# A change to a kernel

A Trainium2 kernel in raw Bass. Each change is traced through the code before it is run; then its result is given, and at the end why.

## The inputs

From the reference program:

~~~python
D_MODEL = 1024
BATCH = 1
SEQ = 512
DEPTH = 2
MIX_WIDTH = D_MODEL
A_HEADS = 4
A_HEAD_DIM = MIX_WIDTH // 2 // A_HEADS
A_WIDTH = A_HEADS * A_HEAD_DIM
B_HEADS = 4
B_HEAD_DIM = MIX_WIDTH // 2 // B_HEADS
B_WIDTH = B_HEADS * B_HEAD_DIM
IN_AB = A_WIDTH + 2 * B_WIDTH
CONV_WIDTH = 31
POOL_WINDOWS = (2, 4, 8, 16)
C_GROUPS = len(POOL_WINDOWS)
C_GROUP_DIM = D_MODEL // C_GROUPS
D_FF = int(math.ceil((8 * D_MODEL / 3) / 256) * 256)
N_EVEN = (DEPTH + 1) // 2
N_ODD = DEPTH // 2
RMS_EPS = 1e-6
LN_EPS = 1e-5
GRID_W = 64
CTX_LEN = 256
N_MIXERS = 2
BLOCK = 128
WINDOW = 128
HEAD_DIM = 64
A_HEADS_2 = D_MODEL // HEAD_DIM
A_KV_HEADS = max(1, A_HEADS_2 // 8)
B_HEADS_2 = D_MODEL // (2 * HEAD_DIM)
D_FF_2 = 4 * D_MODEL
N_MOD = 6
ROPE_BASE = 10000.0
SUBLN_EPS = 1e-5
NEG_INF = -1e30
DEEPNORM_ALPHA = (2 * DEPTH) ** 0.25
DEEPNORM_BETA = (8 * DEPTH) ** -0.25
N_A_LAYERS = (DEPTH + 1) // 2
N_B_LAYERS = DEPTH // 2
_drawn_inputs = setup_inputs
def setup_inputs(seed=0):
    out = dict(first_inputs(seed))
    for name, value in second_inputs(seed + 1).items():
        if name != "x":
            out[name + "_2"] = value
    return out
def setup_inputs(seed=0):
    import zlib
    import numpy as np
    out = dict(_drawn_inputs(seed))
    spreads = {}
    factors = {'conv_b': 3.7,
     'conv_ln_b': 7.282,
     'ctx_2': 3.409,
     'b_ada_2': 3.13,
     'a_wq_2': 5.403,
     'a_wk_2': 5.316,
     'a_sink_2': 8.0,
     'b_lq1_2': 64.0,
     'b_lk1_2': 64.0,
     'b_lq2_2': 8.0,
     'b_lk2_2': 64.0,
     'b_subln_g_2': 8.0}
    for name, (base, spread) in spreads.items():
        noise = np.random.default_rng([zlib.crc32(name.encode()), seed]).standard_normal(out[name].shape)
        drawn = base * np.exp(spread * noise) if base else spread * noise
        out[name] = __import__('jax').numpy.asarray(drawn.astype(out[name].dtype))
    for name, factor in factors.items():
        out[name] = (out[name] * factor).astype(out[name].dtype)
    return out
~~~

## The kernel

This version passes the check below. Parts that the changes do not touch are left out, as marked.

~~~python
import math
from contextlib import ExitStack
import numpy as np
import concourse.bass as bass
import concourse.mybir as mybir
F32 = mybir.dt.float32
F32R = mybir.dt.float32r
BF16 = mybir.dt.bfloat16
ALU = mybir.AluOpType
ACT = mybir.ActivationFunctionType
AX_X = mybir.AxisListType.X
P = 128
D = 1024
KT = D // P
T = 512
C = 256
TT = T + C
BLK = 2048
HALF = BLK // 2
RING = 3
QT = T // P
NTT = TT // P
DH = 64
HEADS_A = 4
TAPS = 31
PADC = TAPS // 2
UP = T + 2 * PADC
EDGE = 8
# ... lines 29 to 45 left out
SUB_OVER = 2.0 ** 48
Q_TILES = [*range(QT, NTT), *range(QT)]
UNITS = [(g, e, n, h) for g in range(2) for e in range(2) for n in Q_TILES for h in range(4)]
N_UNITS = len(UNITS)
LEAD = 3
TAKE_AT = {first + 2 * h: (g, e, h) for first, g, e in ((15, 0, 1), (33, 1, 0), (63, 1, 1)) for h in range(4)}
KEYS_AT = 28
V_FIRST = 2
# ... lines 54 to 62 stand in the diff
B_WOUT = B_WIN + 6
FF_BLOCKS = 5 * FF_IT + 2
B_FF = [B_WOUT + 4, B_WOUT + 4 + FF_BLOCKS + 1]
B_POOL = B_FF[0] + FF_BLOCKS
B_KV = B_FF[1] + FF_BLOCKS
B_WQA = B_KV + 2
B_WOA = B_WQA + 4
ML_BLOCKS = 2 * ML_IT
# ... lines 71 to 74 left out
N_BLOCKS = B_ML1 + ML_BLOCKS
B_ML = [B_ML0, B_ML1]
def is_ada(b):
    for first in B_FF:
        at = b - first
# ... lines 80 to 86 left out
SPLITS = [0]
# ... lines 88 to 90 left out
ADA_GROUP = 32
# ... lines 92 to 101 left out
N_VEC = _n
def build(nc, ins, out):
    ctx = ExitStack()
    with ctx:
# ... lines 106 to 114 left out
        tiles = {n: KT for n in norms}
# ... lines 116 to 133 left out
        for kind, steps in (("ff", FF_IT), ("ml", ML_IT)):
            pair = (kind + "0", kind + "1")
# ... lines 136 to 147 left out
        def sem(name):
            name = shared.get(name, (name, 0))[0]
            if name not in sems:
                sems[name] = ctx.enter_context(nc.semaphore(name))
            return sems[name]
        def when(name, count):
            return sem(name), count + shared.get(name, (name, 0))[1]
        def block_used(b):
            return when("w_used", 2 * b + 2)
        def z_ready(engine, bank):
            if bank in (4, 7):
                engine.wait_ge(*when("w_used", 2 * B_POOL + (1 if bank == 4 else 2)))
            else:
                engine.wait_ge(*when("map_done", 1 if bank in (0, 2, 6) else 2 if bank in (1, 3) else 3))
        X = sb("X", [P, KT, TT])
        Ahi = sb("Ahi", [P, KT, TT], F32R)
        Ahi_at = nc.sbuf_base - 4 * KT * TT
        Alo = sb("Alo", [P, KT, TT], F32R)
        whi = sb("whi", [P, RING, BLK], F32R)
        raw = sb("raw", [P, RING, BLK])
        wlo = nc.alloc_sbuf_tensor_at("wlo", [P, RING, BLK], F32R, offset=nc.sbuf_base - 4 * RING * BLK)
        tmp = sb("tmp", [P, 4, TT])
# ... lines 170 to 173 left out
        vec = sb("vec", [P, N_VEC])
        ident = sb("ident", [P, P])
        ones = sb("ones", [P, P])
        epsr = sb("epsr", [P, 3])
# ... lines 178 to 187 left out
        ARENA = 16128
        arena = sb("arena", [P, ARENA])
        arena_at = nc.sbuf_base - 4 * ARENA
        def carve(at, *shape):
            n = int(np.prod(shape))
            assert at + n <= ARENA, (at, shape)
# ... lines 194 to 199 left out
        hhi = nc.alloc_sbuf_tensor_at("hhi", [P, 3, 2, TT], F32R, offset=arena_at)
        hlo = nc.alloc_sbuf_tensor_at("hlo", [P, 3, 2, TT], F32R, offset=arena_at + 4 * 6 * TT)
        H_END = 12 * TT
        csil, _ = carve(ARENA - KT * ADA_GROUP, KT, ADA_GROUP)
        halves, HALVES_END = carve(H_END, 2, TT)
        dft, at = carve(0, 2, QT, T)
        upad, at = carve(at, 4, UP)
        conv, at = carve(at, 4, T)
        pf, at = carve(at, 4, T)
        zz, at = carve(at, 2, QT * 256)
        csd, at = carve(at, 256)
# ... lines 211 to 216 stand in the diff
        wins, at = carve(HALVES_END, 4, BANDW)
        eye, at = carve(at, BANDW)
        assert at <= HALVES_END + 4 * T
        ending = nc.alloc_sbuf_tensor_at("ending", [P, 2, 4, 2 * P], F32R, offset=arena_at + 4 * HALVES_END)
        arow, at = carve(HALVES_END + 4 * T, 2, 256)
        band = nc.alloc_sbuf_tensor_at("band", [P, 4, BANDW], F32R, offset=arena_at + 4 * at)
        edge = nc.alloc_sbuf_tensor_at("edge", [P, 4, 2, EDGE], F32R, offset=arena_at + 4 * (at + 4 * BANDW))
        icnt, at = carve(at + 4 * BANDW + 8 * EDGE, 4, 2 * EDGE)
        assert at <= ARENA - KT * ADA_GROUP
        O, O_END = carve(0, KT, TT)
        cosq, at = carve(HALVES_END, T)
        sinq, at = carve(at, T)
        masks, base = carve(at, 2, P)
        swapA = halves[:, :, 0:T]
        vT = tmp[:, 1, :]
        kh, kl = (std_r[:, :], Alo[:, 0, :]), (rstd_r[:, :], Alo[:, 1, :])
        probA = [tmp[:, i, 0:641] for i in (2, 3, 0, 1)]
        ptA0, at = carve(O_END, 5, T)
        assert at <= H_END
        kd, at = carve(base, 2, TT)
        vA, at = carve(at, NTT, P)
# ... lines 238 to 247 left out
        aT, at = carve(O_END, NTT, T)
        assert at <= H_END
        vB, at = carve(H_END, NTT, 256)
        assert at == HALVES_END
        q0 = nc.alloc_sbuf_tensor_at("q0", [P, KT, TT], F32R, offset=arena_at)
        at = base - 2 * P
        k012 = nc.alloc_sbuf_tensor_at("k012", [P, 3, TT], F32R, offset=arena_at + 4 * at)
        q1 = nc.alloc_sbuf_tensor_at("q1", [P, KT, 256], F32R, offset=arena_at + 4 * (at + 3 * TT))
        assert at + 3 * TT + KT * 256 <= ARENA
        qB = (q0[:, :, T:TT], q1[:, :, :])
        kB = [[k012[:, 0, :], k012[:, 1, :]], [k012[:, 2, :], rstd_r[:, :]]]
        ps = ctx.enter_context(nc.psum_tensor("ps", [P, 8, 512], F32))
        psf = ps[:, :, :].rearrange("p b n -> p (b n)")
        def turn_at(u):
            return 4 * 512 if u < 7 else 0
        def window(n):
            return (max(0, n - 1), min(QT, n + 2)) if n < QT else (0, 0)
        means, roots, inv = std[:, 0:TT // 4], std[:, 192:192 + TT // 4], std[:, 384:384 + TT // 4]
        def conv_root(h):
# ... lines 267 to 272 stand in the diff
            return [*range(*window(n)), *range(QT, NTT)]
        def scores_at(u, n):
            mid = 2 * (u % 2) * 512 + 512
            return mid if len(keys(n)) == 4 else mid + C - len(keys(n)) * P
        def v(name, i, n=1):
            a = _cols[name][0] + i
            return vec[:, a:a + n]
# ... lines 280 to 283 left out
        def _(sp):
            def load_small(name, dst):
                sp.dma_start(dst, ins[name]).then_inc(sem("small"), 16)
            def load(b, slot, half):
                sp.dma_start(raw[:, slot, half * HALF:(half + 1) * HALF],
                             ins["stream"][b, :, half * HALF:(half + 1) * HALF]).then_inc(sem(f"raw{slot}{half}"), 16)
            for h in range(2):
                sp.dma_start(X[:, 4 * h:4 * h + 4, 0:T], ins["xT"][:, 4 * h:4 * h + 4, :]).then_inc(sem(f"x{h}"), 16)
            sp.dma_start(ident[:, :], ins["ident"]).then_inc(sem("unit"), 16)
            sp.dma_start(vec[:, :], ins["vec"]).then_inc(sem("vec"), 16)
            for b in range(RING):
                for half in range(2):
                    load(b, b, half)
            load_small("csd", csd)
# ... lines 298 to 304 stand in the diff
                        load(RING * i + s, s, half)
            for b in range(N_BLOCKS // RING * RING, N_BLOCKS):
                for half in range(2):
                    sp.wait_ge(*when("w_used", 2 * (b - RING) + half + 1))
                    load(b, b % RING, half)
            for h in range(2):
                sp.wait_ge(*when("l4_res", 4 * h + 4))
                sp.dma_start(out[:, 4 * h:4 * h + 4, :], X[:, 4 * h:4 * h + 4, 0:T]).then_inc(sem("stored"), 16)
            sp.wait_ge(*when("stored", 32))
        @block.gpsimd
        def _(pool):
            def split(s, half, loaded, nth):
                part = slice(half * HALF, (half + 1) * HALF)
                pool.wait_ge(*when(f"raw{s}{half}", loaded))
                pool.sem_inc(sem("w_turn"), 1)
                pool.tensor_scalar(whi[:, s, part], raw[:, s, part], 1.0, 1.0, ALU.mult, ALU.mult).then_inc(sem("w_hi"), 1)
                pool.wait_ge(*when("w_hi", nth))
                pool.tensor_tensor(wlo[:, s, part], raw[:, s, part], whi[:, s, part], ALU.subtract).then_inc(sem("w_split"), 1)
# ... lines 323 to 325 left out
            def split_run(first, end):
                a, z = -(-first // RING), end // RING
                if z - a < 2:
                    for b in range(first, end):
                        split_block(b)
                    return
                for b in range(first, a * RING):
                    split_block(b)
                with pool.Fori(0, z - a) as i:
                    for s in range(RING):
                        split_block(a * RING + s, 2 * RING * i, i)
                for b in range(z * RING, end):
                    split_block(b)
# ... lines 339 to 352 left out
            def band_matrices():
                pool.wait_ge(*when("y_done", HEADS_A))
# ... lines 355 to 360 left out
                pool.tensor_scalar(eye[:, P:2 * P], ident[:, :], 1.0, None, ALU.mult).then_inc(sem("bands"), 1)
# ... lines 362 to 370 left out
                first, last = P - 2 * EDGE, 2 * P + 2 * EDGE
                for g in range(4):
# ... lines 373 to 376 left out
                    pool.tensor_tensor(wins[:, g, first:last], src[:, first - back:last - back],
                                       src[:, first + ahead:last + ahead], ALU.add).then_inc(sem("bands"), 1)
# ... lines 379 to 381 left out
                for g in range(4):
                    pool.wait_ge(*when("bands", 34 + g + 1))
                    pool.tensor_tensor(band[:, g, :], wins[:, g, :], eye, ALU.subtract).then_inc(sem("bands"), 1)
                pool.wait_ge(*when("bands", 42))
                for side in range(2):
                    own = band[:, :, P:3 * P] if side == 0 else band[:, :, 0:2 * P]
                    e0, r0 = (0, EDGE) if side == 0 else (2 * P - EDGE, 0)
                    rest = slice(r0, r0 + 2 * P - EDGE)
# ... lines 390 to 396 stand in the diff
            split_swiglu(1)
            split_run(B_KV, ring_end(B_WOA))
            for u in range(N_UNITS):
                pool.wait_ge(*when("denA", u + 1))
                prob = probA[u % 4][:, 1:1 + len(keys(UNITS[u][2])) * P]
                pool.tensor_scalar(prob, prob, sm[:, u % 8, 2:3], 1.0, ALU.mult, ALU.mult).then_inc(sem("pA"), 1)
            def norm_residual(name, use, cols):
                width = sum(n for _, n in cols)
                pool.wait_ge(*when(f"{name}_kept", 1))
                for i in range(KT + 1):
                    if i < KT:
                        pool.tensor_tensor(X[:, i, 0:width], X[:, i, 0:width], rstd[:, 0:width], ALU.mult).then_inc(sem(f"{name}_y"), 1)
                    if i >= 1:
                        pool.wait_ge(*when(f"{name}_y", i))
                        pool.tensor_scalar(X[:, i - 1, 0:width], X[:, i - 1, 0:width], rg[:, use, i - 1:i], rb[:, use, i - 1:i], ALU.mult,
                                           ALU.add).then_inc(sem(f"{name}_res"), 1)
            split_run(ring_end(B_WOA), ring_end(B_ML0 + 2))
            norm_residual("l1", 1, X_CTX)
            split_run(ring_end(B_ML0 + 2), ring_end(B_QKV + 2))
# ... lines 416 to 420 left out
        def _(pe):
            def product(dst, cols, b, off, rhs, k, kn):
                mm = None
                for w, part in ((whi, 0), (whi, 1), (wlo, 0)):
                    for c, (c0, n) in enumerate(cols):
                        mm = pe.matmul(dst[c], w[:, b % RING, off:off + P], rhs(k, part, c0, n),
                                       start=(k == 0 and w is whi and part == 0), stop=(k == kn - 1 and w is wlo))
                return mm
            def a_rhs(k, part, c0, n):
# ... lines 430 to 432 left out
            def columns(name, blocks, cols, dsts, ready=None):
                for k in range(KT):
                    if ready:
                        pe.wait_ge(*when(ready, k + 1))
                    for n, (ws, at) in enumerate(blocks):
                        if k % 4 == 0:
                            pe.wait_ge(*when("w_split", ws + (k // 4 + 1)))
                        for j in range(2):
                            mm = product(dsts[2 * n + j], cols, at, k * 256 + j * P, a_rhs, k, KT)
                            if j == 0 and k == KT - 1:
                                mm.then_inc(sem(name), 1)
                            if j == 1 and k == 3 and n == 0:
                                mm.then_inc(sem("w_used"), 1)
                            if j == 1 and k == KT - 1:
                                mm.then_inc(sem("w_used"), 2 if n else 1)
# ... lines 448 to 461 left out
            def norm_squares(name, cols):
                for k in range(KT):
                    pe.wait_ge(*when(f"{name}_sq", k + 1))
                    quarters(SQUARES[name], cols, tmp[:, k % 4, :], k).then_inc(sem(f"{name}_sum"), 1)
# ... lines 466 to 475 left out
            def done(mm, name, ends_block):
                mm.then_inc(sem("w_used" if ends_block else name), 2 if ends_block else 1)
            def dense(name, b0, cols, ready, first_two=True):
                slots = 8 // len(cols)
                dst = [[ps[:, (j % slots) * len(cols) + c, 0:n] for c, (_, n) in enumerate(cols)] for j in range(8)]
                blocks = [(SPLITS[b0 + i], b0 + i) for i in range(4)]
                for i in ((0, 2, 3) if ready else range(4)):
# ... lines 483 to 485 left out
                    columns(f"{name}_done", blocks[i:i + 1 + both], cols, dst[2 * i:], ready if both else None)
            pe.wait_ge(*when("setup", 1))
            pe.wait_ge(*when("unit", 16))
            norm_squares("n1", X_ONLY)
            win = [(SPLITS[B_WIN + i], B_WIN + i) for i in range(6)]
            banks = [[ps[:, j, :]] for j in range(8)]
            columns("win_done", win[0:2], X_ONLY, banks[0:4], "n1_out")
            columns("win_done", win[2:3], X_ONLY, banks[4:6])
# ... lines 494 to 500 stand in the diff
                mm = pe.matmul(ps[:, 4 + c, :], csd[:, c * P:(c + 1) * P], fmap, start=True, stop=True)
            mm.then_inc(sem("csm_done"), 1)
            for h in range(HEADS_A):
# ... lines 504 to 577 stand in the diff
                    for g in range(4):
                        k = 4 * half + g
                        mm = pe.matmul(ps[ADA_GROUP * g:ADA_GROUP * (g + 1), 6 + e, 0:256], csil[:, k, :],
                                       raw[:, at % RING, k * 256:(k + 1) * 256], start=(half == 0), stop=(half == 1),
                                       skip_group_check=True)
                    mm.then_inc(sem("w_used"), 1)
            def ada_select(name, pairs):
                pe.wait_ge(*when(f"{name}_arow", 2 * pairs))
# ... lines 586 to 589 left out
            def down_job(name, i, ws, at, m, rhs, cols, slots):
                if m % 4 == 0:
                    pe.wait_ge(*when("w_split", ws + (m // 4 + 1)))
# ... lines 593 to 596 left out
                mm.then_inc(sem("w_used" if m % 4 == 3 else f"{name}_down"), 1)
            def swiglu(f, name, ready):
                B0 = B_FF[f]
                def up(i, at, more, rounds):
                    for part in range(2):
                        ada(at + 2 * part, part, rounds)
                        pe.wait_ge(*when(f"{name}_silu" if part == 0 else f"{name}_mul", 2 * i))
# ... lines 604 to 614 left out
                def step(i, at, s, more=0, rounds=0):
                    pe.wait_ge(*when(f"{name}_ada", i + 1))
                    up(i + 1, at, more, rounds)
                    down(i, at + 4, s, more)
# ... lines 619 to 640 left out
            def pool_turned():
                pe.wait_ge(*when("n3_row", 1))
                pe.matmul(ps[:, 7, 0:QT], std[:, 0:P], ident[:, 0:P:32], start=True, stop=True,
                          skip_group_check=True).then_inc(sem("n3_col"), 1)
# ... lines 645 to 675 left out
                    pool_features(1, (2,)).then_inc(sem("w_used"), 1)
# ... lines 677 to 682 left out
            pool_features(3, (3,)).then_inc(sem("w_used"), 1)
# ... lines 684 to 695 left out
            mm.then_inc(sem("w_used"), 2)
# ... lines 697 to 736 left out
            def window_values(four, part):
# ... lines 738 to 742 left out
                for t in range(len(ks)):
                    if t // 2 == part:
                        heads = ptA[four % 2][:, t, :].rearrange("p (a h q) -> p h a q", a=2, h=2)
# ... lines 746 to 753 left out
            for u in range(N_UNITS + LEAD + 3):
# ... lines 755 to 764 left out
                four, part = divmod(u - LEAD - 4, 4)
# ... lines 766 to 878 left out
        def _(act):
            def copy(dst, src, scale=1.0):
                return act.activation(dst, src, ACT.Copy, scale=scale)
# ... lines 882 to 890 left out
            def norm_std(name, width, eps):
                act.wait_ge(*when(f"{name}_sum", KT))
                act.activation(roots[:, 0:width // 4], ps[:, SQUARES[name], 0:width // 4], ACT.Sqrt, scale=1.0 / D,
                               bias=epsr[:, eps:eps + 1]).then_inc(sem(f"{name}_std"), 1)
            def split_hi(name, src, ready, each, width):
                for k in range(KT):
                    act.wait_ge(*when(ready, each * (k + 1)))
                    copy(Ahi[:, k, 0:width], src(k)).then_inc(sem(f"{name}_hi"), 1)
# ... lines 899 to 905 left out
            def split_hi_modulated(name, use, cols):
                for nth, part in enumerate(PASSES[name]):
                    for k in range(KT):
                        act.wait_ge(*when(f"{name}_m", len(part) * (nth * KT + k + 1)))
                        for c in part:
                            c0, n = cols[c]
                            mm = act.activation(Ahi[:, k, c0:c0 + n], tmp[:, k % 4, c0:c0 + n], ACT.Identity,
                                                bias=s2[:, use, k, c:c + 1])
                        mm.then_inc(sem(f"{name}_hi"), 1)
            def layernorm(name, cols, use):
                width = sum(n for _, n in cols)
                act.wait_ge(*when(f"{name}_part", 1))
                copy(means[:, 0:width // 4], ps[:, PARTS[name], 0:width // 4]).then_inc(sem(f"{name}_parts"), 1)
# ... lines 919 to 923 left out
                for k in range(KT):
                    act.wait_ge(*when(f"{name}_y", k + 1))
                    act.activation(X[:, k, 0:width], X[:, k, 0:width], ACT.Identity,
                                   bias=v("ln2_b", KT + k)).then_inc(sem(f"{name}_res"), 1)
            act.wait_ge(*when("setup", 4))
            rms("n1", "x", 0)
            act.wait_ge(*when("lam", 2))
            act.activation(lamt[:, 2:4], lamt[:, 0:2], ACT.Exp).then_inc(sem("lam"), 1)
            for t, j in enumerate((2, 3, 6, 7)):
                if j % 2:
                    act.wait_ge(*block_used(B_WIN + j // 2))
                else:
                    act.wait_ge(*when("win_done", j // 2 + 1))
                act.activation(tmp[:, t, 0:T], ps[:, j, :], ACT.Sigmoid).then_inc(sem("sig"), 1)
            act.wait_ge(*when("csm_done", 1))
            for c in range(2):
                copy(csm[:, :, c * P:(c + 1) * P], ps[:, 4 + c, :].rearrange("p (h e) -> p h e", h=HEADS_A)).then_inc(sem("csm"), 1)
            for h in range(HEADS_A):
                j = 8 + h
                if j % 2:
# ... lines 944 to 950 stand in the diff
                    act.wait_ge(*when("y_done", h - 1))
                zb = (4 + 2 * (h % 2)) * 512
# ... lines 953 to 983 stand in the diff
                    for e in range(2):
                        act.wait_ge(*block_used(b_a + gap * e))
                        copy(arow[:, e, :], ps[:, 6 + e, 0:256]).then_inc(sem(f"{name}_arow"), 1)
                def step(i, b, slot, first):
                    rows(b, 1 if first else 2)
                    for j in range(2):
                        if j:
                            act.wait_ge(*block_used(b + 2 if first else b + 1))
                        else:
                            act.wait_ge(*when(f"{name}_up", 2 * i + 1))
                        if not first:
                            act.wait_ge(*when(f"{name}_mul", 2 * i + j - 1))
                        act.activation(tmp[:, 2 + j, 0:T], ps[:, j, :], ACT.Silu).then_inc(sem(f"{name}_silu"), 1)
                    for j in range(2):
                        act.wait_ge(*when(f"{name}_mul", 2 * i + j + 1))
                        copy(hhi[:, slot, j, 0:T], tmp[:, j, 0:T]).then_inc(sem(f"{name}_hi"), 1)
                step(0, B0, 0, True)
                with act.Fori(0, FF_IT // 3) as p:
# ... lines 1002 to 1011 left out
            for k in range(KT):
                act.wait_ge(*when("ff0_dfree", 8 * FF_IT + k + 1))
                copy(Ahi[:, k, 0:T], X[:, k, 0:T], v("mix_g", KT + k)).then_inc(sem("n3_hi"), 1)
                if k >= 4:
                    act.wait_ge(*when("n3_sum", k - 3))
                act.activation(tmp[:, k % 4, 0:T], X[:, k, 0:T], ACT.Square).then_inc(sem("n3_sq"), 1)
            act.wait_ge(*when("n3_sum", KT))
            copy(std[:, 0:P], ps[:, 7, 0:P]).then_inc(sem("n3_row"), 1)
            act.wait_ge(*when("n3_col", 1))
            act.activation(sm[:, 0, 0:QT], ps[:, 7, 0:QT], ACT.Sqrt, scale=1.0 / D, bias=epsr[:, 0:1]).then_inc(sem("n3_std"), 1)
# ... lines 1022 to 1027 left out
            for name, dst in (("cosq", cosq), ("sinq", sinq), ("masks", masks.rearrange("p a k -> p (a k)"))):
                act.dma_start(dst, ins[name]).then_inc(sem("tables"), 16)
# ... lines 1030 to 1053 left out
            def take_query(g, e, h):
                half = slice(DH * (h % 2), DH * (h % 2) + DH)
# ... lines 1056 to 1110 left out
            def mlp(l, name, cols):
                B0 = B_ML[l]
                width = sum(n for _, n in cols)
                def step(i, b_u, slot, first):
                    for j in range(2):
                        if j:
                            act.wait_ge(*block_used(b_u))
                        else:
                            act.wait_ge(*when(f"{name}_up", i + 1))
                        if not first:
                            act.wait_ge(*when(f"{name}_mul", 2 * i + j - 1))
                        for c, (c0, n) in enumerate(cols):
                            mm = act.activation(tmp[:, 2 + j, c0:c0 + n], ps[:, j * len(cols) + c, 0:n], ACT.Relu)
                        mm.then_inc(sem(f"{name}_relu"), 1)
                    for j in range(2):
                        act.wait_ge(*when(f"{name}_mul", 2 * i + j + 1))
                        copy(hhi[:, slot, j, 0:width], tmp[:, j, 0:width]).then_inc(sem(f"{name}_hi"), 1)
# ... lines 1128 to 1215 left out
        def _(dve):
            def split_lo(out_sem, hi_sem, k, src, width):
                dve.wait_ge(*when(hi_sem, k + 1))
                dve.tensor_tensor(Alo[:, k, 0:width], src, Ahi[:, k, 0:width], ALU.subtract).then_inc(sem(out_sem), 1)
# ... lines 1220 to 1223 left out
            def scaled(name, k, g, dst, width=T):
# ... lines 1225 to 1246 left out
            def layernorm(name, cols, use):
                width = sum(n for _, n in cols)
                dve.wait_ge(*when(f"{name}_mu", 1))
                for k in range(KT):
                    for c, (c0, n) in enumerate(cols):
                        dve.scalar_tensor_tensor(out=X[:, k, c0:c0 + n], in0=ps[:, MEAN[name] + c, 0:n], scalar=-1.0 / D,
                                                 in1=X[:, k, c0:c0 + n], op0=ALU.mult, op1=ALU.add).then_inc(sem(f"{name}_d"), 1)
# ... lines 1254 to 1265 left out
                for k in range(KT):
                    scaled(name, k, ("ln2_g", KT), X[:, k, 0:width], width).then_inc(sem(f"{name}_y"), 1)
            dve.memset(ones[:, :], 1.0).then_inc(sem("setup"), 1)
            for i, e in enumerate((RMS_EPS, LN_EPS, LN_EPS * SUB_SCALE * SUB_SCALE)):
                dve.memset(epsr[:, i:i + 1], e).then_inc(sem("setup"), 1)
            dve.memset(upad, 0.0).then_inc(sem("upad"), 1)
            dve.memset(csil, 0.0).then_inc(sem("csil"), 1)
            dve.wait_ge(*when("vec", 16))
# ... lines 1274 to 1277 left out
            dve.tensor_reduce(lamt[:, 0:2], products, AX_X, ALU.add).then_inc(sem("lam"), 1)
            rms("n1", ("mix_g", 0))
            dve.wait_ge(*when("lam", 3))
            dve.tensor_tensor(lamt[:, 4:5], lamt[:, 2:3], lamt[:, 3:4], ALU.subtract).then_inc(sem("lam"), 1)
            dve.wait_ge(*when("lam", 4))
            dve.tensor_scalar(lamt[:, 5:6], lamt[:, 4:5], LAM_INIT, -1.0, ALU.add, ALU.mult).then_inc(sem("lam"), 1)
            dve.tensor_scalar(lamt[:, 6:7], v("subln_g", 0), 1.0 - LAM_INIT, SUB_SCALE, ALU.mult, ALU.mult).then_inc(sem("lam"), 1)
            dve.wait_ge(*when("upad", 1))
            w = _cols["conv_w"][0]
            def gated(t):
                dve.wait_ge(*when("sig", t + 1))
                dve.tensor_tensor(upad[:, t, PADC:PADC + T], ps[:, t % 2 + 4 * (t // 2), :], tmp[:, t, 0:T],
                                  ALU.mult).then_inc(sem("u"), 1)
            def taps(pair, done, tap):
# ... lines 1292 to 1309 stand in the diff
                dve.reciprocal(conv_inv(h), conv_root(h)).then_inc(sem("crstd"), 1)
# ... lines 1311 to 1336 stand in the diff
            for h in range(2, 4):
                split_lo("mix_out", "mix_hi", 4 + h, tmp[:, h, 0:T], T)
            dve.wait_ge(*when("unit", 16))
            dve.tensor_reduce(sel[:, :], ident[:, :].rearrange("p (g c) -> p c g", g=P // ADA_GROUP)[:, 0:2, :], AX_X,
                              ALU.add).then_inc(sem("sel"), 1)
            for j in range(8):
                if j % 2:
# ... lines 1344 to 1350 stand in the diff
                def mods(pair):
                    dve.wait_ge(*when(f"{name}_sel", pair + 1))
                    a = _cols["b_ada"][0] + f * 2 * N_MOD * KT
                    dve.tensor_tensor(modT[:, f, bass.ds(4 * pair, 4), :].rearrange("p k s -> p (k s)"), ps[:, 6, 0:8],
                                      vec[:, bass.ds(8 * pair + a, 8)], ALU.add).then_inc(sem(f"{name}_ada"), 1)
                def hidden(i, b_u, j, first=False):
                    if j:
# ... lines 1358 to 1361 left out
                    if not first:
                        dve.wait_ge(*when(f"{name}_h", 2 * i + j - 1))
                    dve.tensor_tensor(tmp[:, j, 0:T], ps[:, 2 + j, :], tmp[:, 2 + j, 0:T], ALU.mult).then_inc(sem(f"{name}_mul"), 1)
                def hidden_lo(i, slot, j):
                    dve.wait_ge(*when(f"{name}_hi", 2 * i + j + 1))
                    dve.tensor_tensor(hlo[:, slot, j, 0:T], tmp[:, j, 0:T], hhi[:, slot, j, 0:T],
                                      ALU.subtract).then_inc(sem(f"{name}_h"), 1)
                def add_down(i, b_d, m):
                    if m % 4 == 3:
                        dve.wait_ge(*when("w_used", 2 * b_d + (m // 4 + 1)))
# ... lines 1372 to 1374 left out
                    dve.tensor_tensor(X[:, m, 0:T], ps[:, 4 + m % 2, :], X[:, m, 0:T], ALU.add).then_inc(sem(f"{name}_dfree"), 1)
                def step(i, b, slot):
                    for j in range(2):
                        hidden(i + 1, b + 3, j)
                    mods(i + 1)
                    for m in range(KT):
                        add_down(i, b + 4, m)
                        if m < 2:
                            hidden_lo(i + 1, slot, m)
# ... lines 1384 to 1474 left out
                dve.scalar_tensor_tensor(out=X[:, k, 0:T], in0=X[:, k, 0:T], scalar=rg[:, 0, k:k + 1], in1=norm_scale("n5", 0, T),
                                         op0=ALU.mult, op1=ALU.mult).then_inc(sem("n5_res"), 1)
# ... lines 1477 to 1493 left out
            def take_query(g, e, h):
                half = slice(DH * (h % 2), DH * (h % 2) + DH)
# ... lines 1496 to 1517 left out
            for u in range(N_UNITS + LEAD + 4):
# ... lines 1519 to 1532 left out
                four, part = divmod(u - LEAD - 7, 4)
# ... lines 1534 to 1721 left out
def stream(a):
    blocks = []
    win = by_inputs(a["w_in_ab"][0])
# ... lines 1725 to 1768 left out
def kernel(**inputs):
# ... lines 1770 to 1779 left out
    ins = {n: nc.dram_tensor(f"in_{n}", x.shape, F32, kind="ExternalInput").ap() for n, x in arrays.items()}
# ... lines 1781 to 1784 left out
~~~

## The check

Each version is built for the chip and then run in the instruction-level simulator with its race detector on. The run must end, and the outputs must be finite and agree with the reference within bounds. A version can fail by a data race, a semaphore race, a deadlock, NaN or inf, wrong values, a read of memory that it has not written, or a refusal by the build. The simulator fills memory that was never written with NaN and refuses most reads of bytes that still belong to an earlier tile. The race detector takes semaphore waits and drains, with what follows from them, as order. Queue order serves between TensorE's matmuls and transposes, except in the row-tile case below; on another engine it does not order a compute instruction's write after an earlier compute instruction's read, whatever the distance. It also counts as data races, when nothing orders them, two engines on one PSUM bank and 32-partition quadrant, reads included; two matmuls from different row tiles of one tiling mode into one bank and quadrant; and two Pool instructions in which different Q7 cores both read or both write the same 16 partitions, the cores being counted from each operand's start partition. A wait on an engine's compute instruction covers its earlier compute instructions. Most reads of SBUF or PSUM bytes last written under another tensor's name are refused, padding included.

## Change 1, to the kernel above

~~~diff
--- before.py
+++ after.py
@@ -54,9 +54,16 @@
 TURNED_B = [[], [], [0], [1], [2], [3], [], [4], [5], [6, 7]]
 X_ONLY = [(0, T)]
 X_CTX = [(0, T), (T, C)]
+WOUT_BANK = (6, 7, 4, 5, 0, 1, 2, 3)
+PF_BANK = (0, 1, 6, 7)
+CONV_BANK = 2
+GATES_AT = 14
+LO_AT = {14: 0, 18: 1, 22: 2, 26: 3}
+NORM_AT = {19: "centred", 23: "inverse", 26: "scaled"}
+LAST_LO_AT = 29
 PARTS = {"l1": 0, "l2": 0, "l3": 0, "l4": 0}
 MEAN = {"l1": 2, "l2": 2, "l3": 1, "l4": 1}
-SQUARES = {"n1": 6, "n2": 0, "n4": 0, "n5": 0, "l1": 0, "l2": 0, "l3": 2, "l4": 2}
+SQUARES = {"n1": 6, "n2": 6, "n4": 0, "n5": 0, "l1": 0, "l2": 0, "l3": 2, "l4": 2}
 RSTD = {"n1": 7, "n2": 5, "n4": 5, "n5": 3, "l1": 4, "l2": 4, "l3": 4, "l4": 3}
 PASSES = {"l1": [(0, 1)], "l2": [(0,), (1,)], "l3": [(0,)], "n5": [(0, 1)]}
 B_WIN = 0
@@ -211,6 +218,10 @@
         fmap, at = carve(at, 4 * P)
         csm, at = carve(at, 4, 256)
         assert at <= ARENA - KT * ADA_GROUP
+        w9 = nc.alloc_sbuf_tensor_at("w9", [P, BLK], F32, offset=arena_at)
+        w9lo = nc.alloc_sbuf_tensor_at("w9lo", [P, BLK], F32R, offset=arena_at)
+        w9hi = nc.alloc_sbuf_tensor_at("w9hi", [P, BLK], F32R, offset=arena_at + 4 * BLK)
+        assert 2 * BLK <= 2 * QT * T
         zhi = nc.alloc_sbuf_tensor_at("zhi", [P, QT, D], F32R, offset=arena_at)
         zlo = nc.alloc_sbuf_tensor_at("zlo", [P, QT, D], F32R, offset=arena_at + 4 * QT * D)
         assert 2 * QT * D <= H_END
@@ -267,6 +278,8 @@
             return std[:, h % 2 * P:h % 2 * P + P]
         def conv_inv(h):
             return std[:, 2 * P + h % 2 * P:3 * P + h % 2 * P]
+        def norm_bank(h):
+            return 4 + h if h < 2 else h
         def norm_scale(name, c0, n):
             return psf[:, RSTD[name] * 512 + c0:RSTD[name] * 512 + c0 + n]
         def keys(n):
@@ -298,7 +311,22 @@
             load_small("fmap", fmap)
             sp.dma_start(dft.rearrange("p a b c -> p (a b c)"), ins["dft"]).then_inc(sem("dft"), 16)
             sp.dma_start(X[:, :, T:TT], ins["ctxT"]).then_inc(sem("tables"), 16)
-            with sp.Fori(1, N_BLOCKS // RING) as i:
+            last = B_WOUT + 3
+            for b in range(RING, last):
+                for half in range(2):
+                    sp.wait_ge(*when("w_used", 2 * (b - RING) + half + 1))
+                    load(b, b % RING, half)
+            sp.wait_ge(*when("y_done", HEADS_A))
+            for half in range(2):
+                part = slice(half * HALF, (half + 1) * HALF)
+                sp.wait_ge(*when("w_split", SPLITS[B_WOUT] + half + 1))
+                sp.dma_start(w9[:, part], ins["stream"][last, :, part]).then_inc(sem(f"raw{last % RING}{half}"), 16)
+            for b in range(last + 1, last + RING):
+                for half in range(2):
+                    sp.wait_ge(*when("w_used", 2 * (b - RING) + half + 1))
+                    load(b, b % RING, half)
+            assert (last + RING) % RING == 0
+            with sp.Fori((last + RING) // RING, N_BLOCKS // RING) as i:
                 for s in range(RING):
                     for half in range(2):
                         sp.wait_ge(*when("w_used", 2 * RING * i + (2 * (s - RING) + half + 1)))
@@ -390,7 +418,14 @@
                     pool.tensor_scalar(ending[:, side, :, rest], own[:, :, rest], 1.0, None, ALU.mult).then_inc(sem("bands"), 1)
                     pool.tensor_tensor(ending[:, side, :, e0:e0 + EDGE], own[:, :, e0:e0 + EDGE], edge[:, :, side, :],
                                        ALU.add).then_inc(sem("bands"), 1)
-            split_run(0, B_FF[0])
+            split_run(0, B_WOUT + 3)
+            for half in range(2):
+                b = B_WOUT + 3
+                part = slice(half * HALF, (half + 1) * HALF)
+                pool.wait_ge(*when(f"raw{b % RING}{half}", 16 * (b // RING) + 16))
+                pool.tensor_scalar(w9hi[:, part], w9[:, part], 1.0, 1.0, ALU.mult, ALU.mult).then_inc(sem("w_hi"), 1)
+                pool.wait_ge(*when("w_hi", SPLITS[b] + half + 1))
+                pool.tensor_tensor(w9lo[:, part], w9[:, part], w9hi[:, part], ALU.subtract).then_inc(sem("w_split"), 1)
             band_matrices()
             split_swiglu(0)
             split_block(B_POOL)
@@ -494,7 +529,8 @@
             columns("win_done", win[3:4], X_ONLY, banks[6:8])
             pe.wait_ge(*when("u", 2))
             columns("win_done", win[4:5], X_ONLY, banks[0:2])
-            columns("win_done", win[5:6], X_ONLY, banks[2:4])
+            pe.wait_ge(*when("sig", 4))
+            columns("win_done", win[5:6], X_ONLY, banks[6:8])
             pe.wait_ge(*when("small", 16 * N_SMALL))
             pe.wait_ge(*when("u", 4))
             for c in range(2):
@@ -504,74 +540,79 @@
                 pe.wait_ge(*when("pf", h + 1))
                 if h == 0:
                     pe.wait_ge(*when("csm", 2))
+                elif h == 1:
+                    pe.wait_ge(*when("pf", HEADS_A))
                 else:
-                    if h >= 2:
-                        pe.wait_ge(*when("z", h - 1))
+                    pe.wait_ge(*when("z", h - 1))
                 zb = (4 + 2 * (h % 2)) * 512
                 for t in range(QT):
                     mm = pe.matmul(psf[:, zb + t * 256:zb + (t + 1) * 256], pf[:, h, t * P:(t + 1) * P], csm[:, h, :],
                                    start=True, stop=True)
                 mm.then_inc(sem("z_done"), 1)
-            for h in range(HEADS_A):
+            def fourier(h):
                 pe.wait_ge(*when("z", h + 1))
-                if h == 0:
-                    pe.wait_ge(*when("dft", 16))
+                if h >= 2:
+                    pe.wait_ge(*when("mix_out", h - 1))
                 for t in range(QT):
                     for c in range(2):
-                        mm = pe.matmul(ps[:, h, :], zz[:, h % 2, t * 256 + c * P:t * 256 + (c + 1) * P], dft[:, c, t, :],
+                        mm = pe.matmul(ps[:, h % 2, :], zz[:, h % 2, t * 256 + c * P:t * 256 + (c + 1) * P], dft[:, c, t, :],
                                        start=(t == 0 and c == 0), stop=(t == QT - 1 and c == 1))
                 mm.then_inc(sem("y_done"), 1)
-            def conv_mean(h):
-                pe.wait_ge(*when("conv", h + 1))
-                if h >= 2:
-                    pe.wait_ge(*when("cy", h - 1))
-                pe.matmul(ps[:, 6 + h % 2, :], ones[:, :], conv[:, h, :], start=True, stop=True).then_inc(sem("cmu"), 1)
-            def conv_squares(h):
-                pe.wait_ge(*when("csq", h + 1))
-                for q in range(4):
-                    mm = pe.matmul(ps[32 * q:32 * q + 32, 5, h % 2 * P:h % 2 * P + P], ones[:, 0:32], tmp[:, h, q * P:(q + 1) * P],
-                                   start=True, stop=True, skip_group_check=True)
-                mm.then_inc(sem("cvar"), 1)
-            def conv_spread(h):
-                pe.wait_ge(*when("crstd", h + 1))
-                for q in range(4):
-                    mm = pe.matmul(ps[:, 6 + h % 2, q * P:(q + 1) * P], ident[:, 32 * q:32 * q + 1].to_broadcast([P, P]),
-                                   conv_inv(h), start=True, stop=True, skip_group_check=True)
-                mm.then_inc(sem("cspread"), 1)
-            def wout(j, first, end):
-                for k in range(first, end):
-                    pe.wait_ge(*when("mix_out", k + 1))
-                    if k % 4 == 0 or k == first:
-                        pe.wait_ge(*when("w_split", SPLITS[B_WOUT + j // 2] + k // 4 + 1))
-                    mm = product([ps[:, j, :]], X_ONLY, B_WOUT + j // 2, k * 256 + j % 2 * P, a_rhs, k, KT)
-                if end == KT:
-                    mm.then_inc(sem("w_used" if j % 2 else "wout_done"), 2 if j % 2 else 1)
-            for h in range(2):
-                conv_mean(h)
-            pe.wait_ge(*when("mix_out", 4))
-            wout(0, 0, 4)
-            for h in range(2):
-                conv_squares(h)
-            wout(1, 0, 4)
-            for h in range(2):
-                conv_spread(h)
-            for j in range(2, 5):
-                wout(j, 0, 4)
-            for j in range(5):
-                wout(j, 4, 6)
-            for h in range(2, 4):
-                conv_mean(h)
-            for h in range(2, 4):
-                conv_squares(h)
-            for h in range(2, 4):
-                conv_spread(h)
-            pe.wait_ge(*when("cstd", 4))
-            wout(5, 0, 6)
-            for j in range(6):
-                wout(j, 6, KT)
-            for j in range(6, 8):
-                pe.wait_ge(*when("cy", j - 3))
-                wout(j, 0, KT)
+            def conv_means(heads):
+                for h in heads:
+                    pe.wait_ge(*when("conv", h + 1))
+                    pe.matmul(ps[:, norm_bank(h), :], ones[:, :], conv[:, h, :], start=True, stop=True).then_inc(sem("cmu"), 1)
+            def conv_squares(heads):
+                for h in heads:
+                    pe.wait_ge(*when("csq", h + 1))
+                    for q in range(4):
+                        mm = pe.matmul(ps[32 * q:32 * q + 32, norm_bank(h), 0:P], ones[:, 0:32], tmp[:, h, q * P:(q + 1) * P],
+                                       start=True, stop=True, skip_group_check=True)
+                    mm.then_inc(sem("cvar"), 1)
+            def conv_spread(heads):
+                for h in heads:
+                    pe.wait_ge(*when("crstd", h + 1))
+                    for q in range(4):
+                        mm = pe.matmul(ps[:, norm_bank(h), q * P:(q + 1) * P], ident[:, 32 * q:32 * q + 1].to_broadcast([P, P]),
+                                       conv_inv(h), start=True, stop=True, skip_group_check=True)
+                    mm.then_inc(sem("cspread"), 1)
+            def wout(tiles, first, end):
+                for j in tiles:
+                    b = B_WOUT + j // 2
+                    for k in range(first, end):
+                        pe.wait_ge(*when("mix_out", k + 1))
+                        if k % 4 == 0 or k == first:
+                            pe.wait_ge(*when("w_split", SPLITS[b] + k // 4 + 1))
+                        at = k * 256 + j % 2 * P
+                        hi, lo = (w9hi, w9lo) if j >= 6 else (whi[:, b % RING, :], wlo[:, b % RING, :])
+                        for w, a in ((hi, Ahi), (hi, Alo), (lo, Ahi)):
+                            mm = pe.matmul(ps[:, WOUT_BANK[j], :], w[:, at:at + P], a[:, k, 0:T],
+                                           start=(k == 0 and w is hi and a is Ahi), stop=(k == KT - 1 and w is lo))
+                    if end == KT:
+                        mm.then_inc(sem("w_used" if j % 2 else "wout_done"), 2 if j % 2 else 1)
+            pe.wait_ge(*when("dft", 16))
+            fourier(0)
+            fourier(1)
+            pe.wait_ge(*when("z", 3))
+            conv_means((0, 1))
+            fourier(2)
+            conv_squares((0, 1))
+            fourier(3)
+            conv_spread((0, 1))
+            pe.wait_ge(*when("z", 4))
+            wout((0, 1), 0, 4)
+            pe.wait_ge(*when("cy", 2))
+            wout((2, 3), 0, 4)
+            conv_means((2, 3))
+            wout((0, 1, 2), 4, 6)
+            conv_squares((2, 3))
+            wout((3,), 4, 6)
+            wout((4,), 0, 6)
+            conv_spread((2, 3))
+            wout((5,), 0, 6)
+            pe.wait_ge(*when("cy", 4))
+            wout((6, 7), 0, 6)
+            wout(range(8), 6, KT)
             def ada(at, e, rounds=0):
                 for half in range(2):
                     pe.wait_ge(*when(f"raw{at % RING}{half}", 16 * rounds + (16 * (at // RING) + 16)))
@@ -944,7 +985,7 @@
                     act.wait_ge(*block_used(B_WIN + j // 2))
                 else:
                     act.wait_ge(*when("win_done", j // 2 + 1))
-                copy(pf[:, h, :], ps[:, h, :]).then_inc(sem("pf"), 1)
+                copy(pf[:, h, :], ps[:, PF_BANK[h], :]).then_inc(sem("pf"), 1)
             def fourier_mid(h):
                 act.wait_ge(*when("z_done", h + 1))
                 if h >= 2:
@@ -953,31 +994,39 @@
                 copy(zz[:, h % 2, :], psf[:, zb:zb + 1024]).then_inc(sem("z"), 1)
             def fourier_out(h):
                 act.wait_ge(*when("y_done", h + 1))
-                copy(Ahi[:, h, 0:T], ps[:, h, :]).then_inc(sem("mix_hi"), 1)
+                copy(Ahi[:, h, 0:T], ps[:, h % 2, :]).then_inc(sem("mix_hi"), 1)
+            def conv_squared(heads):
+                for h in heads:
+                    act.wait_ge(*when("cd", h + 1))
+                    act.activation(tmp[:, h, 0:T], conv[:, h, :], ACT.Square).then_inc(sem("csq"), 1)
+            def conv_roots(heads):
+                for h in heads:
+                    act.wait_ge(*when("cvar", h + 1))
+                    act.activation(conv_root(h), ps[:, norm_bank(h), 0:P], ACT.Sqrt, scale=1.0 / P,
+                                   bias=epsr[:, 1:2]).then_inc(sem("cstd"), 1)
+            def conv_out(heads):
+                for h in heads:
+                    act.wait_ge(*when("cy", h + 1))
+                    act.activation(tmp[:, h, 0:T], conv[:, h, :], ACT.Silu, bias=v("conv_ln_b", h)).then_inc(sem("csilu"), 1)
+                for h in heads:
+                    act.wait_ge(*when("csilu", h + 1))
+                    copy(Ahi[:, 4 + h, 0:T], tmp[:, h, 0:T]).then_inc(sem("mix_hi"), 1)
             fourier_mid(0)
             fourier_mid(1)
-            for h in range(2, HEADS_A):
-                fourier_mid(h)
-                fourier_out(h - 2)
+            fourier_mid(2)
+            fourier_out(0)
+            fourier_mid(3)
+            fourier_out(1)
+            conv_squared((0, 1))
             fourier_out(2)
+            conv_roots((0, 1))
             fourier_out(3)
-            for pair in ((0, 1), (2, 3)):
-                for h in pair:
-                    act.wait_ge(*when("cd", h + 1))
-                    act.activation(tmp[:, h, 0:T], conv[:, h, :], ACT.Square).then_inc(sem("csq"), 1)
-                for h in pair:
-                    act.wait_ge(*when("cvar", pair[1] + 1))
-                    act.activation(conv_root(h), ps[:, 5, h % 2 * P:h % 2 * P + P], ACT.Sqrt, scale=1.0 / P,
-                                   bias=epsr[:, 1:2]).then_inc(sem("cstd"), 1)
-                for h in pair:
-                    act.wait_ge(*when("cy", h + 1))
-                    act.activation(tmp[:, h, 0:T], conv[:, h, :], ACT.Silu, bias=v("conv_ln_b", h)).then_inc(sem("csilu"), 1)
-                for h in pair:
-                    act.wait_ge(*when("csilu", h + 1))
-                    copy(Ahi[:, 4 + h, 0:T], tmp[:, h, 0:T]).then_inc(sem("mix_hi"), 1)
-                if pair == (0, 1):
-                    act.wait_ge(*when("csil", 1))
-                    act.activation(csil[:, :, 0:2], v("c", 0, 2 * KT).rearrange("p (k s) -> p k s", s=2), ACT.Silu).then_inc(sem("csil"), 1)
+            conv_out((0, 1))
+            act.wait_ge(*when("csil", 1))
+            act.activation(csil[:, :, 0:2], v("c", 0, 2 * KT).rearrange("p (k s) -> p k s", s=2), ACT.Silu).then_inc(sem("csil"), 1)
+            conv_squared((2, 3))
+            conv_roots((2, 3))
+            conv_out((2, 3))
             def swiglu(f, name):
                 B0 = B_FF[f]
                 def rows(b_a, gap):
@@ -1292,18 +1341,20 @@
                 for n, t in enumerate(pair):
                     at = w + t * TAPS + tap
                     shifted = upad[:, t, tap:tap + T]
+                    sums = ps[:, CONV_BANK + n, :]
                     if tap == 0:
                         dve.wait_ge(*when("u", t + 1))
-                        dve.tensor_scalar(conv[:, t, :], shifted, vec[:, at:at + 1], v("conv_b", t), ALU.mult,
-                                          ALU.add).then_inc(sem("tap"), 1)
+                        if t >= 2:
+                            dve.wait_ge(*when("conv", t - 1))
+                        dve.tensor_scalar(sums, shifted, vec[:, at:at + 1], v("conv_b", t), ALU.mult, ALU.add).then_inc(sem("tap"), 1)
                         continue
                     dve.wait_ge(*when("tap", done + n - 1))
-                    mm = dve.scalar_tensor_tensor(out=conv[:, t, :], in0=shifted, scalar=vec[:, at:at + 1], in1=conv[:, t, :],
-                                                  op0=ALU.mult, op1=ALU.add)
-                    mm.then_inc(sem("conv" if tap == TAPS - 1 else "tap"), 1)
+                    last = tap == TAPS - 1
+                    dve.scalar_tensor_tensor(out=conv[:, t, :] if last else sums, in0=shifted, scalar=vec[:, at:at + 1], in1=sums,
+                                             op0=ALU.mult, op1=ALU.add).then_inc(sem("conv" if last else "tap"), 1)
             def centred(h):
                 dve.wait_ge(*when("cmu", h + 1))
-                dve.scalar_tensor_tensor(out=conv[:, h, :], in0=ps[:, 6 + h % 2, :], scalar=-1.0 / P, in1=conv[:, h, :],
+                dve.scalar_tensor_tensor(out=conv[:, h, :], in0=ps[:, norm_bank(h), :], scalar=-1.0 / P, in1=conv[:, h, :],
                                          op0=ALU.mult, op1=ALU.add).then_inc(sem("cd"), 1)
             def inverse(h):
                 dve.wait_ge(*when("cstd", h + 1))
@@ -1311,26 +1362,27 @@
             def scaled_conv(h):
                 dve.wait_ge(*when("cspread", h + 1))
                 dve.wait_ge(*when("cd", h + 1))
-                dve.scalar_tensor_tensor(out=conv[:, h, :], in0=conv[:, h, :], scalar=v("conv_ln_g", h), in1=ps[:, 6 + h % 2, :],
+                dve.scalar_tensor_tensor(out=conv[:, h, :], in0=conv[:, h, :], scalar=v("conv_ln_g", h), in1=ps[:, norm_bank(h), :],
                                          op0=ALU.mult, op1=ALU.mult).then_inc(sem("cy"), 1)
+            steps = {"centred": centred, "inverse": inverse, "scaled": scaled_conv}
             gated(0)
             gated(1)
             for tap in range(TAPS):
                 taps((0, 1), 2 * tap, tap)
-                if tap == 13:
+                if tap == GATES_AT:
                     gated(2)
                     gated(3)
             for tap in range(TAPS):
                 taps((2, 3), 2 * (TAPS - 1) + 2 * tap, tap)
-                if tap in (9, 13, 18, 22):
-                    h = (9, 13, 18, 22).index(tap)
-                    split_lo("mix_out", "mix_hi", h, ps[:, h, :], T)
-                for at, step in ((23, centred), (25, inverse), (28, scaled_conv)):
-                    if tap == at:
-                        for h in range(2):
-                            step(h)
-            for h in range(2):
-                split_lo("mix_out", "mix_hi", 4 + h, tmp[:, h, 0:T], T)
+                if tap in LO_AT:
+                    h = LO_AT[tap]
+                    split_lo("mix_out", "mix_hi", h, ps[:, h % 2, :], T)
+                if tap in NORM_AT:
+                    for h in range(2):
+                        steps[NORM_AT[tap]](h)
+                if tap == LAST_LO_AT:
+                    for h in range(2):
+                        split_lo("mix_out", "mix_hi", 4 + h, tmp[:, h, 0:T], T)
             for step in (centred, inverse, scaled_conv):
                 for h in range(2, 4):
                     step(h)
@@ -1344,7 +1396,7 @@
                     dve.wait_ge(*block_used(B_WOUT + j // 2))
                 else:
                     dve.wait_ge(*when("wout_done", j // 2 + 1))
-                dve.tensor_tensor(X[:, j, 0:T], ps[:, j, :], X[:, j, 0:T], ALU.add).then_inc(sem("wout_evac"), 1)
+                dve.tensor_tensor(X[:, j, 0:T], ps[:, WOUT_BANK[j], :], X[:, j, 0:T], ALU.add).then_inc(sem("wout_evac"), 1)
             def swiglu(f, name):
                 B0 = B_FF[f]
                 dve.sem_inc(sem(f"{name}_dfree"), 8)
~~~

### Trace

**Step 1. Hunks in order.**
- Constants: WOUT_BANK, PF_BANK, CONV_BANK=2 and the tap positions are new. SQUARES["n2"] moves 0→6.
- Arena: w9, w9lo and w9hi lie over words 0..4096.
- norm_bank(h) gives 4, 5, 2, 3.
- SP: blocks 3..8 plain, block 9 into w9, 10 and 11 plain, Fori from 4.
- Pool: split_run(0, 9), then block 9 by hand.
- PE: win block 5 to banks 6,7; pf, z, fourier, conv and wout reordered.
- ACT: pf banks, fourier/conv order.
- DVE: taps accumulate in PSUM banks 2,3; norm steps move; evacuation uses WOUT_BANK.

**Step 2. Space and names of w9.** dft occupies 2*4*512 = 4096 words, and 2*BLK = 4096, so the assert holds. w9 is written by DMA and read as w9. w9hi is written and read under its own name. w9lo lies on w9 as wlo lies on raw, and the subtraction reads and writes the same elements of one dtype. hhi covers words 0..4608 later. Its first write waits for `ff0_mul`, which follows PE's ff0 products, issued after all of wout. No overlap in time.

**Step 3. Block 9's load.** Does the DMA hit live dft? SP waits `y_done` 4, the last dft reader. Can raw00 mix blocks 6 and 9? SP also waits `w_split` at SPLITS[6]+half+1, which follows Pool's wait for block 6's load. Pool then waits 16*3+16 = 64, met by loads 0, 3, 6, 9. Block 12 (i=4, s=0) waits w_used 24-6+1 = 19, past block 9's start. wout adds 2 at each odd j, so 19 is met only at 20, after j=7. Blocks 10 and 11 wait 15/16 and 17/18, the ends of blocks 7 and 8. Slots 1 and 2 are free then.

**Step 4. Pool counts.** split_run(0, 9) has a=0, z=3: the Fori covers 0..8 as it did in split_run(0, 10). Block 9 adds 2 to w_hi and 2 to w_split, the same counts. It drops `pool.sem_inc(sem("w_turn"), 1)` twice. No printed line waits on w_turn, but a waiter may stand in the omitted lines; this remains a risk, not a finding.

**Step 5. Win banks.** Block 5 to banks 6,7 follows `sig` 4, so ACT has read both. PE gets there without needing DVE beyond u 2. pf 0..3 read banks 0, 1, 6, 7 after win_done 5, block_used(4), win_done 6, block_used(5). Right banks, right counts. csm's matmuls write 4,5 after u 4, when gated(2) and gated(3) have read them.

**Step 6. Taps in PSUM.** Tap 0 writes bank 2 after u 1, hence after sig 1; bank 3 after u 2 and sig 2. ACT's reads of these banks are over. Later taps: one PSUM input, fp32, legal on VectorE. Tap 1 waits 1 and 2; tap 30 waits 59 and 60 and increments conv. For the second pair, tap 0 for t=2 waits conv 1 and t=3 waits conv 2, which orders the overwrite behind the last read. Its tap 1 waits 61, 62. The sum is complete in conv before anyone reads it.

**Step 7. z and fourier banks.** z_done h=0 writes 4,5 after csm 2. h=1 writes 6,7 after pf 4. h=2 waits z 1 and h=3 waits z 2. fourier(0) and fourier(1) write banks 0,1, read out by pf already. fourier(2) waits mix_out 1, which covers ACT's copy of bank 0 (through mix_hi) and DVE's subtraction. fourier(3) waits mix_out 2. zz[0] is rewritten by mid(2) after y_done 1, and zz[1] by mid(3) after y_done 2.

**Step 8. Is there a cycle?** Follow DVE's second pair.
- Tap 14 needs mix_hi 1: ACT mid(0), mid(1), mid(2), out(0) need only z_done 3 and y_done 1. Free.
- Tap 18 needs mix_hi 2: mid(3) needs z_done 4 and y_done 2, both issued before conv_means.
- Tap 19 needs cmu 2: PE waited z 3 and conv 2, both met.
- Tap 22 needs mix_hi 3: ACT conv_squared needs cd 2 (tap 19), then y_done 3, which needed mix_out 1.
- Tap 23 needs cstd 2: PE conv_squares follows fourier(2).
- Tap 26 first needs mix_hi 4: fourier(3) needs mix_out 2 and z 4. Then cspread 2 needs crstd from tap 23.
- Tap 29 needs mix_hi 6, from cy 2 at tap 26.
After the loop, centred(2) needs cmu 3. PE must pass `wout((2, 3), 0, 4)`, which needs mix_out 4, cy 2 and w_split 15. PE's next part needs mix_out 6, given at tap 29. The chain closes without a cycle.

**Step 9. Norm banks 4,5.** conv_means follows z 3, so mid(2) has read 4,5. conv_squares(0) overwrites bank 4 after csq 1, hence cd 1. ACT reads bank 4 after cvar 1 while PE may write bank 5: another bank. conv_spread(0) follows crstd 1, hence cstd 1. The four squares per head go to different column tiles, disjoint quadrants. For heads 2,3 the banks are 2,3: conv 3 means bank 2's sum was read, and conv 4 the same for bank 3. conv_root(2) reuses std after cvar 3, which follows DVE's cd 3 and hence inverse(0).

**Step 10. wout.** Tiles 0,1 use banks 6,7 after z 4. Tiles 2,3 use 4,5 after cy 2. Tiles 4,5 use 0,1, whose readers ended by mix_out 4. Tiles 6,7 use 2,3 after cy 4. `w is hi` compares the same object inside the tuple, so start fires once at k=0 and stop once at k=7. Partial groups stay open in separate banks, so no clearing crosses them. Every k in 0..7 is covered for each j: 0..4, 4..6, 6..8, or 0..6, 6..8. Evacuation follows wout_done or w_used in j order with the matching bank.

**Step 11. n2 squares in bank 6.** Bank 6 is tile 0's, evacuated first, which suits squares of X[0] if n2_sq 1 follows wout_evac 1. The question is ada(…, 0), which also writes bank 6, against ACT's square root read of it. If it is issued after the n2 spread, the std→rstd chain orders it. The ff0 prologue and the n2 calls are left out, so this stays unproved either way.

**Step 12. tmp reuse.** Squares into tmp[0..1] follow cd, after gated(0,1). Silu over them follows cy, hence PE's reads. Heads 2,3 are alike.

**Step 13. Weighing.** No printed line gives a fault. Two hidden matters remain: a w_turn waiter (a hang), and an early ada on bank 6 (a race). The riskiest new access is the DMA into dft's bytes, closed by `sp.wait_ge(*when("y_done", HEADS_A))`. The forecast is that the version passes.

Verdict before the run: it passes the check (chance of passing: 77 in 100).

### Result

The version passed the check. It also gave the right result on a Trainium2 chip.

## Why change 1 passed

A near version failed with a semaphore race:

~~~text
SemaphoreRace: SP (I-110) increments semaphore 104:raw00 from 48 to 64 and is not ordered after Pool (I-206)'s wait for it >= 48, which can be met by SP (I-98) (incremented it to 48) and also by this update: on hardware the wait may pass after either.
~~~

From that version to this one:

~~~diff
--- before.py
+++ after.py
@@ -320,4 +320,5 @@
             for half in range(2):
                 part = slice(half * HALF, (half + 1) * HALF)
+                sp.wait_ge(*when("w_split", SPLITS[B_WOUT] + half + 1))
                 sp.dma_start(w9[:, part], ins["stream"][last, :, part]).then_inc(sem(f"raw{last % RING}{half}"), 16)
             for b in range(last + 1, last + RING):
~~~

It could most easily have broken where block 9 leaves the ring. An ordinary load waits on `w_used` of the block three earlier, and where Pool splits that block, PE's use of it follows Pool's split. Block 9 goes into `w9`, so its first gate is `sp.wait_ge(*when("y_done", HEADS_A))`. That frees `dft`'s bytes but says nothing of Pool's wait for block 6's load.

Its increments still go to `raw00` and `raw01`. On `raw00`, blocks 0, 3, 6 and 9 give 16, 32, 48 and 64. In the near version, SP (I-110), the first half of block 9, could raise the count from 48 to 64 before Pool (I-206) had passed its wait for 48, meant for block 6's load by SP (I-98). The message reports exactly this.

The added `sp.wait_ge(*when("w_split", SPLITS[B_WOUT] + half + 1))` closes it. `B_WOUT` is block 6, and Pool posts that count only after its wait on the same half's semaphore. It adds no cycle, since blocks 6, 7 and 8 are issued before it. The deciding rule, from the message, is that an increment must be ordered after a wait which an earlier increment was meant to meet, or after the increments which that wait counted. The DMA skill page warns likewise that two DMAs in flight on one semaphore can satisfy a wait early. The near version on a chip: not run.

The trace in hindsight. The forecast was right. One detail is false: step 2 says the subtraction works on "the same elements of one dtype", but `w9` is declared F32 and `w9lo` F32R. The elements do coincide, as both views start at `arena_at` with the same shape and 4-byte elements, and `raw` and `wlo` differ in dtype in the same way. Step 3 decided it: it asked "Can raw00 mix blocks 6 and 9?" and closed that with the `w_split` wait, the line the near version lacked. Its counts hold on recount: 64 for block 9's wait, 19 for block 12's first half, met at 20. Step 13 ranked the write over `dft` as riskiest, a separate hazard that `y_done` closes. Steps 4, 11 and 13 left two doubts on unprinted code: a waiter on `w_turn`, and `ada` against the n2 norm in bank 6. The passing version shows neither a hang nor a bank race in the simulator. The chip run gave the right result, which does not itself prove the bank ordering.

To carry over. When a load is moved out of a ring buffer but keeps the ring's semaphore, check that its increment is still ordered after the consumer's wait for the previous load on that semaphore, or after the increments which that wait counted, separately from whether its new destination is free.
